# A change to a kernel

A Trainium2 kernel in raw Bass. Each change is traced through the code before it is run; then its result is given, and at the end why.

## The inputs

From the reference program:

~~~python
D_MODEL = 1024
BATCH = 1
SEQ = 256
DEPTH = 2
HEAD_DIM = 64
ROT_DIM = HEAD_DIM // 4
ROPE_THETA = 500000.0
A_HEADS = D_MODEL // HEAD_DIM
A_KV_HEADS = 4
A_GROUP = A_HEADS // A_KV_HEADS
CMP_BLOCK = 32
CMP_STRIDE = 16
CMP_HID = 256
SLC_BLOCK = 64
N_SEL = 16
NSA_WIN = 512
Q_BLOCK = 128
A_Q = A_HEADS * HEAD_DIM
A_KV = A_KV_HEADS * HEAD_DIM
A_SPLITS = tuple(A_Q + i * A_KV for i in range(7))
A_IN = A_Q + 6 * A_KV + 3 * A_HEADS
B_HEADS = D_MODEL // HEAD_DIM
B_KV_HEADS = 2
B_GROUP = B_HEADS // B_KV_HEADS
SWA_WIN = 128
SWA_BLOCK = 128
B_Q = B_HEADS * HEAD_DIM
B_KV = B_KV_HEADS * HEAD_DIM
D_FF = 2816
N_EXPERTS = 8
TOP_K = 2
D_FF_EXPERT = 3584
MOE_BLOCK = 128
N_A_LAYERS = DEPTH // 2
N_B_LAYERS = DEPTH - N_A_LAYERS
N_DENSE = (DEPTH + 1) // 2
N_MOE = DEPTH // 2
ALPHA = (2 * DEPTH) ** 0.25
BETA = (8 * DEPTH) ** -0.25
LN_EPS = 1e-5
NEG = -1e30
FORCE = 1e9
kernel_name = "yoco_nsa_swa_sink_moe_deepnorm"
_drawn_inputs = setup_inputs
def setup_inputs(seed: int = 0) -> dict:
    key = jax.random.key(seed)
    ks = jax.random.split(key, 20)
    f32 = jnp.float32
    nrm = lambda k, shape, s: jax.random.normal(k, shape, f32) * s
    return {
        "x": nrm(ks[0], (BATCH, SEQ, D_MODEL), 1.0),
        "positions": jnp.arange(SEQ, dtype=jnp.int32)[None, :] + jax.random.randint(ks[1], (BATCH, 1), 0, 4096, dtype=jnp.int32),
        "w_in_a": nrm(ks[2], (N_A_LAYERS, D_MODEL, A_IN), D_MODEL ** -0.5),
        "w_out_a": nrm(ks[3], (N_A_LAYERS, A_Q, D_MODEL), BETA * A_Q ** -0.5),
        "cmp_pos": nrm(ks[4], (N_A_LAYERS, 2, CMP_BLOCK, HEAD_DIM), 0.1),
        "cmp_w1": nrm(ks[5], (N_A_LAYERS, 2, CMP_BLOCK * HEAD_DIM, CMP_HID), (CMP_BLOCK * HEAD_DIM) ** -0.5),
        "cmp_w2": nrm(ks[6], (N_A_LAYERS, 2, CMP_HID, HEAD_DIM), CMP_HID ** -0.5),
        "w_kv_shared": nrm(ks[7], (D_MODEL, 2 * B_KV), D_MODEL ** -0.5),
        "w_q_b": nrm(ks[8], (N_B_LAYERS, D_MODEL, B_Q), D_MODEL ** -0.5),
        "w_out_b": nrm(ks[9], (N_B_LAYERS, B_Q, D_MODEL), BETA * B_Q ** -0.5),
        "sinks_b": nrm(ks[10], (N_B_LAYERS, B_HEADS), 0.5),
        "ln_g": 1.0 + nrm(ks[11], (DEPTH, 2, D_MODEL), 0.02),
        "ln_b": nrm(ks[12], (DEPTH, 2, D_MODEL), 0.02),
        "dense_w_in": nrm(ks[13], (N_DENSE, D_MODEL, 2 * D_FF), D_MODEL ** -0.5),
        "dense_w_out": nrm(ks[14], (N_DENSE, D_FF, D_MODEL), BETA * D_FF ** -0.5),
        "moe_router": nrm(ks[15], (N_MOE, D_MODEL, N_EXPERTS), D_MODEL ** -0.5),
        "moe_w_in": nrm(ks[16], (N_MOE, N_EXPERTS, D_MODEL, 2 * D_FF_EXPERT), D_MODEL ** -0.5),
        "moe_w_out": nrm(ks[17], (N_MOE, N_EXPERTS, D_FF_EXPERT, D_MODEL), BETA * D_FF_EXPERT ** -0.5),
    }
def setup_inputs(seed=0):
    import zlib
    import numpy as np
    out = dict(_drawn_inputs(seed))
    spreads = {}
    factors = {'cmp_pos': 3.519, 'sinks_b': 8.0}
    for name, (base, spread) in spreads.items():
        noise = np.random.default_rng([zlib.crc32(name.encode()), seed]).standard_normal(out[name].shape)
        drawn = base * np.exp(spread * noise) if base else spread * noise
        out[name] = __import__('jax').numpy.asarray(drawn.astype(out[name].dtype))
    for name, factor in factors.items():
        out[name] = (out[name] * factor).astype(out[name].dtype)
    return out
~~~

## The kernel

This version passes the check below. Parts that the changes do not touch are left out, as marked.

~~~python
from contextlib import ExitStack
import concourse.bass as bass
from concourse import mybir
from concourse.bass import ds
F32 = mybir.dt.float32
F32R = mybir.dt.float32r
BF16 = mybir.dt.bfloat16
I32 = mybir.dt.int32
ALU = mybir.AluOpType
ACT = mybir.ActivationFunctionType
X = mybir.AxisListType.X
P = 128
SEQ, D, HD = 256, 1024, 64
NT = SEQ // P
DC = D // P
ROT = HD // 4
ROPE_THETA = 500000.0
A_IN, A_KV = 2608, 256
CMP_STRIDE, CMP_HID = 16, 256
# ... lines 20 to 28 left out
UNIT = 2048
RING = 7
SPLITS = 3
# ... lines 32 to 81 left out
JOBS_A = attention_jobs(("cmp", "slc", "win"))
# ... lines 83 to 90 left out
def decoder_kernel(nc, x, positions, w_in_a, w_out_a, cmp_pos, cmp_w1, cmp_w2, w_kv_shared, w_q_b, w_out_b,
                   sinks_b, ln_g, ln_b, dense_w_in, dense_w_out, moe_router, moe_w_in, moe_w_out, out):
    ctx = ExitStack()
    with ctx:
        def sb(name, shape, dt=F32):
            return ctx.enter_context(nc.sbuf_tensor(name, shape, dt))
        def sem(name):
            return ctx.enter_context(nc.semaphore(name))
        ident = sb("ident", [P, P])
        identb = sb("identb", [P, P], BF16)
        onesb = sb("onesb", [P, P], BF16)
        earlier = sb("earlier", [P, P], BF16)
# ... lines 103 to 111 left out
        ang = sb("ang", [P, 3, NT, ROT // 2])
        cc = sb("cc", [P, NT, ROT])
        ss = sb("ss", [P, NT, ROT])
        rot1 = sb("rot1", [P, 8, ROT])
        rot2 = sb("rot2", [P, 8, ROT])
        posr = sb("posr", [16, 2, P])
        posT = sb("posT", [P, 2, 16])
        w2 = sb("w2", [P, 2, 2, 2, HD])
# ... lines 120 to 142 left out
        base = [-(-nc.sbuf_base // 64) * 64]
        def place(*parts):
            size = 0
            found = []
            for name, shape, dt in parts:
# ... lines 148 to 151 left out
                size = max(size, n)
            base[0] += size
            return found if len(found) > 1 else found[0]
        ring = place(("ring", [P, RING, UNIT], F32))
        wh = place(("wh", [P, SPLITS, UNIT], F32R))
        wl = place(("wl", [P, SPLITS, UNIT], F32R))
# ... lines 158 to 160 left out
        hTh = place(("hTh", [P, DC, SEQ], F32R))
        hTl = place(("hTl", [P, DC, SEQ], F32R))
# ... lines 163 to 176 left out
        kcT = room(5120, P)
        vs = room(5248, NT, 256)
        vw = room(5760, NT, 256)
        vc = room(6272, P)
# ... lines 181 to 183 left out
        hid = room(8448, 2, CMP_HID)
        hidT = room(8960, 2, 2, P)
# ... lines 186 to 200 left out
        bank = [ctx.enter_context(nc.psum_tensor(f"bank{i}", [P, 512], F32)) for i in range(8)]
        landed = [sem(f"landed{i}") for i in range(RING)]
        rounded = sem("rounded")
        split = sem("split")
        used = sem("used")
        x_landed = sem("x_landed")
# ... lines 207 to 212 stand in the diff
        trig_in = sem("trig_in")
        trig = sem("trig")
        turned = sem("turned")
        moved_a = sem("moved_a")
# ... lines 217 to 222 stand in the diff
        cmp_high = sem("cmp_high")
        cmp_low = sem("cmp_low")
        cmp_act = sem("cmp_act")
        cmp_kv = sem("cmp_kv")
        kc_ready = sem("kc_ready")
        vc_ready = sem("vc_ready")
# ... lines 229 to 277 left out
        def start_item(sp, n):
            kind, c, k = ITEMS[n]
            sig = landed[n % RING]
            slot = ring[:, n % RING, :]
# ... lines 282 to 291 left out
            elif kind in ("out_a", "out_b"):
                for b in range(2):
                    dst = slot[b * HD:(b + 1) * HD, :].rearrange("p (r n) -> p r n", r=4)
                    cols = slice(512 * c, 512 * c + 512)
                    src = out_a[b, :, k, :, cols] if kind == "out_a" else out_b[b, :, 4 * k:4 * k + 4, cols]
                    sp.dma_start(dst, src).then_inc(sig, 16)
# ... lines 298 to 302 left out
            elif kind == "kv":
# ... lines 304 to 307 left out
        def size_of(n):
            return DC * 48 if ITEMS[n][:2] == ("in_a", 5) else UNIT
        BEFORE = [32 * sum(1 for n in range(N_FIRST) if n % RING == s) for s in range(RING)]
        def expert_landed(eng, i, k):
            s = (N_FIRST + k) % RING
            nth = sum(1 for j in range(k + 1) if (N_FIRST + j) % RING == s)
            eng.wait_ge(landed[s], BEFORE[s] + 16 * nth + 16 * (PER_EXPERT // RING) * i)
        def expert_used(eng, i, k):
            eng.wait_ge(used, N_FIRST + k + 1 + PER_EXPERT * i)
        def moved(eng, n):
            if n >= 0:
                mine = [m for m in range(n + 1) if MOVER[m] == MOVER[n]]
                eng.wait_ge(moved_v if MOVER[n] == "v" else moved_a, len(mine))
        T_X = 0
        T_A = T_X + 4
        first_a = [T_A + sum(TURNS[p[0]] for p in PROJ_A[:j]) for j in range(len(PROJ_A) + 1)]
        T_HID = first_a[-1]
        T_JA = T_HID + 1
        T_H1 = T_JA + len(JOBS_A)
        T_H2 = T_H1 + 4
        T_B = T_H2 + 4
        first_b = [T_B + sum(TURNS[p[0]] for p in PROJ_B[:j]) for j in range(len(PROJ_B) + 1)]
        T_JB = first_b[-1]
# ... lines 331 to 338 stand in the diff
            sp.wait_ge(x_landed, 16)
            for n in range(N_FIRST):
                if n >= RING:
                    sp.wait_ge(split, n - RING + 1)
                start_item(sp, n)
            def expert_item(i, k, expert):
                kind, f, half = EXPERT[k]
                s = (N_FIRST + k) % RING
                sp.wait_ge(split, N_FIRST + k - RING + 1 + PER_EXPERT * i)
                if kind == "o":
                    src = e_out[ds(expert, 1), :, 4 * f + 2 * half:4 * f + 2 * half + 2, :]
                    dst = ring[:, s, :].rearrange("p (c n) -> p c n", c=2)
                else:
                    at = (kind == "u") * FFE + 512 * f
                    src = e_in[ds(expert, 1), :, 4 * half:4 * half + 4, at:at + 512]
                    dst = ring[:, s, :].rearrange("p (c n) -> p c n", c=4)
                sp.dma_start(dst, src.rearrange("e p c n -> (e p) c n")).then_inc(landed[s], 16)
            for k in range(PER_EXPERT):
                if k == RING:
# ... lines 358 to 367 left out
        def _(pool):
            n = [0]
            def step(ins):
                n[0] += 1
                ins.then_inc(consts_step, 1)
                pool.wait_ge(consts_step, n[0])
# ... lines 374 to 379 stand in the diff
            step(pool.memset(causal[:, :, :], 0.0))
            step(pool.memset(window[:, :, :], 0.0))
            for m in (causal, window):
                step(pool.affine_select(out=m[:, 1, :], in_=m[:, 1, :], compare_op=ALU.is_ge, fill=NEG, base=0,
                                        pattern=[[-1, P]], channel_multiplier=1))
            step(pool.affine_select(out=window[:, 0, :], in_=window[:, 0, :], compare_op=ALU.is_ge, fill=NEG, base=-1,
                                    pattern=[[1, P]], channel_multiplier=-1))
            step(pool.memset(cmpmask[:, :, :, :], NEG))
            for tt in range(NT):
                for g in range(4):
                    part = cmpmask[:, tt, g, 16 * g:16 * g + 16]
                    step(pool.memset(part, 0.0))
                    step(pool.affine_select(out=part, in_=part, compare_op=ALU.is_ge, fill=NEG,
                                            base=P * tt - (2 * CMP_STRIDE - 1), pattern=[[-CMP_STRIDE, 16]],
                                            channel_multiplier=1))
            step(pool.memset(seen[:, :], 1.0))
            step(pool.affine_select(out=seen[:, 0:1], in_=seen[:, 0:1], compare_op=ALU.is_ge, fill=0.0,
                                    base=-(2 * CMP_STRIDE - 1), pattern=[[0, 1]], channel_multiplier=1))
            step(pool.memset(onesb[:, :], 1.0))
            step(pool.affine_select(out=earlier[:, :], in_=onesb[:, :], compare_op=ALU.is_ge, fill=0.0, base=-1,
                                    pattern=[[1, P]], channel_multiplier=-1))
            step(pool.iota(slots[:, :], [[1, P]], base=0, channel_multiplier=0, allow_small_or_imprecise_dtypes=True))
            step(pool.iota(order[:, :, :], [[0, NT], [-1, NE]], base=NE, channel_multiplier=0,
                           allow_small_or_imprecise_dtypes=True))
            step(pool.memset(cmp_in[:, :, :, :], 0.0))
            pool.memset(slotx[:, :, 16:17], -1.0).then_inc(consts, 1)
            pool.memset(gatex[:, :, 16:17], 0.0).then_inc(consts, 1)
        @block.scalar
        def _(act_e):
            act_e.dma_start(h[:, :, :], x[0].rearrange("(t p) d -> p t d", p=P)).then_inc(x_landed, 16)
            act_e.dma_start(pos_i[:, :], positions[0].rearrange("(t p) -> p t", p=P),
                            allow_slow_non_contiguous=True).then_inc(pos_landed, 16)
            act_e.dma_start(posr[:, :, :], cmp_pos[0].rearrange("v (j a) d -> j v (a d)", a=2)).then_inc(small_landed, 16)
            for kv in range(2):
                for twice in range(2):
                    act_e.dma_start(w2[:, kv, :, twice, :], cmp_w2[0, kv].rearrange("(c p) d -> p c d", p=P))\
                         .then_inc(small_landed, 16)
            act_e.dma_start(router[:, :, :], moe_router[0].rearrange("(c p) e -> p c e", p=P),
                            allow_slow_non_contiguous=True).then_inc(small_landed, 16)
            act_e.dma_start(sink[:, :], sinks_b[0:1, :].to_broadcast([P, 16])).then_inc(small_landed, 16)
            def load_norm(k):
# ... lines 421 to 429 stand in the diff
                    act_e.wait_ge(landed[n % RING], 32 * (n // RING + 1))
                    if n >= SPLITS:
                        act_e.wait_ge(used, n - SPLITS + 1)
                    size = size_of(n)
                    act_e.activation(wh[:, n % SPLITS, 0:size], ring[:, n % RING, 0:size], ACT.Copy).then_inc(rounded, 1)
                n_round[0] = max(n_round[0], upto)
            def turn_h(first):
                for n in range(4):
# ... lines 438 to 449 stand in the diff
                src = bank[j % 4]
                s = stage[:, j % 2, :]
                if j >= 2:
                    act_e.wait_ge(turned, nturn[j - 1])
                if kind == "cmpkv":
                    act_e.activation(s.rearrange("p (g a d) -> p g a d", g=8, a=2)[:, :, 0, :],
                                     src[:, :].rearrange("p (g d) -> p g d", g=8), ACT.Copy).then_inc(staged_a, 1)
                elif kind in ("slckv", "winkv", "kv"):
                    nk = w // 2
                    v = vw if kind == "winkv" else vs
                    act_e.activation(v[:, tt, 0:nk], src[:, nk:w], ACT.Copy)
                    act_e.activation(s[:, 0:nk].rearrange("p (g d) -> p g d", d=HD)[:, :, ROT:],
                                     src[:, 0:nk].rearrange("p (g d) -> p g d", d=HD)[:, :, ROT:], ACT.Copy)\
                         .then_inc(staged_a, 1)
                elif kind == "gate":
                    act_e.activation(gates[:, tt, :], src[:, 0:48], ACT.Sigmoid).then_inc(staged_a, 1)
                elif kind in ("q0", "q1"):
                    act_e.activation(s[:, 0:512].rearrange("p (r b d) -> p b r d", r=4, b=2),
                                     src[:, :].rearrange("p (b r d) -> p b r d", b=2, r=4), ACT.Copy)\
                         .then_inc(staged_a, 1)
                else:
                    b = int(kind[-1])
                    act_e.activation(s.rearrange("p (r b d) -> p b r d", r=8, b=2)[:, b, :, ROT:],
                                     src[:, :].rearrange("p (r d) -> p r d", r=8)[:, :, ROT:], ACT.Copy)\
                         .then_inc(staged_a, 1)
            def take_turned(j, proj, first):
                for t, n in enumerate(range(first[j], first[j + 1])):
                    if n % 2 == 0:
                        copy_projection(act_e, n, proj[j], t)
# ... lines 479 to 485 stand in the diff
                    lo = 1 if tt == 0 else 0
                    act_e.activation(kcvT[64:128, t, :, tt * P + lo - 1:tt * P + P - 1],
                                     src[64:128, :].rearrange("p (g n) -> p g n", g=4)[:, :, lo:], ACT.Copy)\
                         .then_inc(moved_a, 1)
                elif kind in ("slckv", "winkv"):
                    act_e.activation((ksT if kind == "slckv" else kwT)[:, :, cols],
                                     src[:, 0:256].rearrange("p (g n) -> p g n", g=2), ACT.Copy).then_inc(moved_a, 1)
                elif kind in ("q0", "q1"):
                    pb = int(kind[-1])
                    act_e.activation((qrT if t else qT)[:, 4 * pb:4 * pb + 4, cols],
                                     src[:, :].rearrange("p (g n) -> p g n", g=4), ACT.Copy).then_inc(moved_a, 1)
                elif kind == "kv":
                    act_e.activation(ksT[:, 0, cols], src[:, 0:P], ACT.Copy).then_inc(moved_a, 1)
                else:
                    act_e.activation(qrT[:, 4 * t:4 * t + 4, cols],
                                     src[:, :].rearrange("p (g n) -> p g n", g=4), ACT.Copy).then_inc(moved_a, 1)
            def projections(proj, base, first, last):
                for m in range(len(last) + 1):
                    if m < len(last):
                        split_weights(last[m] + SPLITS)
                    if m >= 1:
                        for tt in range(NT):
                            take_turned(NT * (m - 1) + tt, proj, first)
                    if m < len(last):
                        for tt in range(NT):
                            stage_part(NT * m + tt, proj, base, first, last)
                    if m == 1 and proj is PROJ_A:
                        act_e.wait_ge(cmp_sum, 1)
                        act_e.activation(cmp_h[:, :, :, :], cmp_in, ACT.Copy).then_inc(cmp_high, 1)
            projections(PROJ_A, 0, first_a, LAST_A)
# ... lines 516 to 522 stand in the diff
            if T_HID % 2 == 0:
# ... lines 524 to 533 stand in the diff
                    if i < len(jobs):
                        _, pb, b, tt, h0, nh, w, _, _ = jobs[i]
                        act_e.wait_ge(shifted, base + i + 1)
                        if i >= 3:
                            act_e.wait_ge(turned, first + i - 2)
# ... lines 539 to 545 left out
                    if 2 <= i < len(jobs) + 2 and (first + i - 2) % 2 == 0:
                        n = first + i - 2
                        act_e.wait_ge(turned, n + 1)
                        if i >= 4:
                            act_e.wait_ge(summed, base + i - 3)
                        act_e.activation(pT[:, n % 2, :], bank[4 + n % 2][:, :], ACT.Copy).then_inc(moved_a, 1)
                    if i >= 4:
                        _, pb, b, tt, _, _, _, _, closes = jobs[i - 4]
                        if closes:
                            act_e.wait_ge(summed, base + i - 3)
                            act_e.activation(hTh[b * 64:b * 64 + 64, 4 * pb:4 * pb + 4, tt * P:tt * P + P],
                                             bank[6 + accs % 2][b * 64:b * 64 + 64, :].rearrange("p (r n) -> p r n", r=4),
                                             ACT.Copy).then_inc(heads_high, 1)
# ... lines 559 to 568 left out
            split_weights(n_out + SPLITS)
            norm_part(0)
            turn_h(T_H1)
            split_weights(n_out + SPLITS + 1)
            for c in range(N_DENSE + 1):
                if c < N_DENSE:
                    n = AT["dense_in"] + 2 * c
                    split_weights(n + 1 + SPLITS)
# ... lines 577 to 580 left out
                if c >= 1:
                    act_e.wait_ge(act_ready, c)
                    act_e.activation(actTh[:, 2 * c - 2:2 * c, :],
                                     silu[:, (c - 1) % 2, :].rearrange("p (a n) -> p a n", a=2), ACT.Copy)\
                         .then_inc(act_high, 1)
            n_down = AT["dense_out"] + N_DENSE - 1
            split_weights(n_down + SPLITS)
            norm_part(1)
            turn_h(T_H2)
# ... lines 590 to 592 left out
            attention(JOBS_B, len(JOBS_A), T_JB, 8, True)
            split_weights(N_FIRST)
            def split_expert(i, k):
                expert_landed(act_e, i, k)
                expert_used(act_e, i, k - SPLITS)
                n = N_FIRST + k
                act_e.activation(wh[:, n % SPLITS, :], ring[:, n % RING, :], ACT.Copy).then_inc(rounded, 1)
            norm_part(2)
            turn_h(T_H3)
            act_e.wait_ge(gap_ready, 1)
            act_e.activation(top[:, 5, :, :], top[:, 4, :, :], ACT.Exp).then_inc(gap_exp, 1)
            def take_rows(value):
                act_e.wait_ge(e_rows, value)
                for q in range(2):
                    ins = act_e.activation(xgTh[:, 4 * q:4 * q + 4, :],
                                           bank[2 + q][:, :].rearrange("p (c n) -> p c n", c=4), ACT.Copy)
                ins.then_inc(e_rows_high, 1)
            def expert_step(i):
                for k in range(PER_EXPERT):
                    for what, f in EXPERT_WORK.get(k, ()):
# ... lines 613 to 616 left out
                        elif what == "turn":
                            act_e.wait_ge(e_turned, i * FT + f + 2)
                            act_e.activation(eactTh[:, f % 2, :, :],
                                             bank[4 + f % 2][:, :].rearrange("p (c n) -> p c n", c=4), ACT.Copy)\
                                 .then_inc(e_high, 1)
                        elif what == "y":
                            expert_used(act_e, i, -1)
                            act_e.activation(ysb[:, 0:512], bank[6][:, :], ACT.Copy).then_inc(e_y_a, 1)
# ... lines 625 to 633 left out
            act_e.activation(ysb[:, 0:512], bank[6][:, :], ACT.Copy).then_inc(e_y_a, 1)
# ... lines 635 to 638 left out
        def _(pe):
            def ready(n):
                pe.wait_ge(split, n + 1)
            def part(n, tile, size=UNIT):
                return tile[:, n % SPLITS, 0:size]
            def product(out_, lhs, rhs, start, stop):
                (lh, ll), (rh, rl) = lhs, rhs
                pe.matmul(out_, lh, rh, start=start, stop=False, skip_group_check=True)
                pe.matmul(out_, ll, rh, start=False, stop=False, skip_group_check=True)
                return pe.matmul(out_, lh, rl, start=False, stop=stop, skip_group_check=True)
# ... lines 649 to 656 stand in the diff
                    ins = pe.transpose(b[:, at:at + rows], src, ident[0:rows, 0:rows])
                    at += rows
                ins.then_inc(turned, 1)
            def turn_h(first):
# ... lines 661 to 678 stand in the diff
                    ready(n)
                    wts = both(n, depth, DC * w if w < 256 else UNIT)
                    for tt in range(NT):
                        for c in range(depth):
                            cc_ = (n - first_item) * depth + c
                            lhs = [t[:, cc_, tt * P:tt * P + P] for t in (hTh, hTl)]
                            ins = product(bank[(NT * m + tt) % 4][:, 0:w], lhs, [t[:, c, :] for t in wts],
                                          cc_ == 0, cc_ == DC - 1)
                    ins.then_inc(used, 1)
            def turn_projection(j, proj, base, first):
                kind, _, tt, w = proj[j]
                pe.wait_ge(staged_a, base + j + 1)
                pe.wait_ge(staged_v, base + j + 1)
                s = stage[:, j % 2, :]
                if kind == "cmpkv":
                    for kv in range(2):
                        turn(first[j] + kv, [s[:, (4 * kv + g) * P:(4 * kv + g + 1) * P] for g in range(4)])
                elif kind in ("slckv", "winkv"):
                    turn(first[j], [s[:, g * P:(g + 1) * P] for g in range(2)])
                elif kind in ("q0", "q1"):
                    for t in range(2):
                        turn(first[j] + t, [s[:, 512 * t + r * P:512 * t + (r + 1) * P] for r in range(4)])
                elif kind == "kv":
                    turn(first[j], [s[:, 0:P]])
                elif kind == "qb1":
                    for t in range(2):
                        turn(first[j] + t, [s[:, (4 * t + r) * P:(4 * t + r + 1) * P] for r in range(4)])
            def projections(proj, base, first, last):
                for m in range(len(last) + 1):
                    if m < len(last):
                        project(m, proj, base, last)
                    if m >= 1:
                        for tt in range(NT):
                            turn_projection(NT * (m - 1) + tt, proj, base, first)
            projections(PROJ_A, 0, first_a, LAST_A)
            pe.wait_ge(cmp_low, 1)
            for kv in range(2):
                for k in range(2):
                    n = AT["cmp"] + 2 * kv + k
# ... lines 718 to 724 stand in the diff
            pe.wait_ge(cmp_act, 1)
# ... lines 726 to 735 stand in the diff
                accs = acc_base
                for i in range(len(jobs) + 3):
                    if i < len(jobs):
                        br, pb, b, tt, h0, nh, w, _, _ = jobs[i]
                        if base + i >= 4:
                            pe.wait_ge(expd, base + i - 3)
# ... lines 742 to 750 left out
                        half = slice(64 * b, 64 * b + 64)
                        keys = {"cmp": kcT[half, :], "slc": ksT[half, pb, 0:w], "win": kwT[half, pb, 0:w],
# ... lines 753 to 757 left out
                    if 2 <= i < len(jobs) + 2:
                        pe.wait_ge(normed, base + i - 1)
                        turn(first + i - 2, [ex[:, (i - 2) % 3, c * P:c * P + P] for c in range(4)])
                    if i >= 3:
                        br, pb, b, tt, h0, nh, w, opens, closes = jobs[i - 3]
                        n = first + i - 3
                        moved(pe, n)
# ... lines 765 to 767 left out
                        v = {"cmp": vc, "slc": vs, "win": vw, "swa": vs}[br]
                        cols = slice(0, P) if br in ("cmp", "swa") else slice(P * pb, P * pb + P)
# ... lines 770 to 781 left out
            def mix_out(n0, heads):
                pe.wait_ge(heads_out, heads)
                for half in range(2):
                    for k in range(2):
# ... lines 786 to 788 left out
                        for tt in range(NT):
                            for r in range(4):
                                lhs = [t[:, 4 * k + r, tt * P:tt * P + P] for t in (hTh, hTl)]
# ... lines 792 to 798 left out
            pe.wait_ge(kc_ready, 1)
            pe.wait_ge(vc_ready, 1)
# ... lines 801 to 873 left out
            pe.sem_inc(e_turned, 1)
            pe.sem_inc(e_putT, 1)
            gather(1)
            with pe.Fori(0, steps) as i:
                for k, (kind, f, half) in enumerate(EXPERT):
# ... lines 879 to 885 left out
                    pe.wait_ge(split, n + 1 + PER_EXPERT * i)
                    if kind == "o":
                        wts = both(n, 2)
                        for j in range(2):
                            for side in range(2):
                                ins = product(bank[6 + side][:, :],
# ... lines 892 to 894 left out
                    else:
                        wts = both(n, 4)
                        for c in range(4):
                            ins = product(bank[2 * (f % 2) + (kind == "u")][:, :],
# ... lines 899 to 904 left out
                    if k in TURN_AFTER:
# ... lines 906 to 911 left out
                        for j in range(4):
                            ins = pe.transpose(bank[4 + t % 2][:, j * P:j * P + P], act[:, t % 2, j * P:j * P + P],
                                               ident[:, :])
                        ins.then_inc(e_turned, 1)
                        if t == FT - 1:
                            pe.wait_ge(e_put, i + 1)
                            for tt in range(NT):
                                ins = pe.transpose(bank[5][:, tt * P:tt * P + P], put[:, tt, :], ident[:, :])
# ... lines 920 to 923 left out
        @block.vector
        def _(dve):
            n_step = [0]
            def step(ins):
# ... lines 928 to 933 stand in the diff
            for tt in range(NT):
                step(dve.tensor_scalar(ang[:, 0, tt, :], freq[:, :], pos_f[:, tt:tt + 1], None, ALU.mult))
            a, turns, r = ang[:, 0, :, :], ang[:, 1, :, :], ang[:, 2, :, :]
            step(dve.tensor_scalar(turns, a, 0.15915494309189535, 12582912.0, ALU.mult, ALU.add))
            step(dve.tensor_scalar(turns, turns, 12582912.0, None, ALU.subtract))
# ... lines 939 to 941 left out
            step(dve.tensor_scalar(r, turns, -1.0, None, ALU.mult))
            step(dve.tensor_tensor(r, turns, r, ALU.max))
            dve.tensor_scalar(r, r, -1.0, 1.5707963267948966, ALU.mult, ALU.add).then_inc(trig_in, 1)
            dve.wait_ge(trig, 2)
# ... lines 946 to 976 stand in the diff
                s = ss[:, tt, :].rearrange("p (a n) -> p a n", a=1).to_broadcast(wide)
                dve.tensor_tensor(rot1[:, 0:heads, :], src, c, ALU.mult)
                step(dve.tensor_tensor(rot2[:, 0:heads, :], src, s, ALU.mult))
                dve.tensor_tensor(dst[..., 0:8], rot1_of(dst, heads, 0), rot2_of(dst, heads, 8), ALU.add)
# ... lines 981 to 987 left out
            def stage_part(j, proj, base, nturn):
                kind, _, tt, w = proj[j]
                if j >= 1:
                    dve.wait_ge(staged_v, base + j)
                dve.wait_ge(staged_a, base + j + 1)
                src = bank[j % 4]
# ... lines 994 to 996 left out
                if kind == "cmpkv":
                    dve.tensor_copy(s.rearrange("p (g a d) -> p g a d", g=8, a=2)[:, :, 1, :],
                                    src[:, :].rearrange("p (g d) -> p g d", g=8)).then_inc(staged_v, 1)
                elif kind in ("slckv", "winkv", "kv"):
                    nk = w // 2
                    rotate(src[:, 0:nk].rearrange("p (g d) -> p g d", d=HD)[:, :, 0:ROT],
# ... lines 1003 to 1007 left out
                elif kind in ("q0", "q1"):
                    dst = s[:, 512:1024].rearrange("p (r b d) -> p b r d", r=4, b=2)
                    dve.tensor_copy(dst[:, :, :, ROT:],
                                    src[:, :].rearrange("p (b r d) -> p b r d", b=2, r=4)[:, :, :, ROT:])
                    rotate(src[:, :].rearrange("p (r d) -> p r d", r=8)[:, :, 0:ROT], dst[:, :, :, 0:ROT], tt, 8)\
                        .then_inc(staged_v, 1)
                else:
                    b = int(kind[-1])
                    rotate(src[:, :].rearrange("p (r d) -> p r d", r=8)[:, :, 0:ROT],
                           s.rearrange("p (r b d) -> p b r d", r=8, b=2)[:, b, :, 0:ROT], tt, 8).then_inc(staged_v, 1)
            def take_turned(j, proj, first):
                kind, _, tt, _ = proj[j]
                cols = slice(tt * P, tt * P + P)
                for t, n in enumerate(range(first[j], first[j + 1])):
# ... lines 1022 to 1028 stand in the diff
                        dve.tensor_copy(kcvT[0:64, t, :, cols], four[0:64])
                        ins = dve.tensor_copy(kcvT[64:128, t, :, tt * P + lo - 1:tt * P + P - 1], four[64:128, :, lo:])
                    elif kind in ("slckv", "winkv"):
                        ins = dve.tensor_copy((ksT if kind == "slckv" else kwT)[:, :, cols],
                                              src[:, 0:256].rearrange("p (g n) -> p g n", g=2))
# ... lines 1034 to 1036 left out
                    elif kind == "kv":
                        ins = dve.tensor_copy(ksT[:, 0, cols], src[:, 0:P])
                    else:
                        ins = dve.tensor_copy(qrT[:, 4 * t:4 * t + 4, cols], four)
                    ins.then_inc(moved_v, 1)
            def build_cmp_in():
                moved(dve, first_a[2] - 1)
                moved(dve, first_a[2] - 2)
                for kv in range(2):
                    for g in range(4):
                        by_row = kcvT[:, kv, g, :].rearrange("p (n s two) -> p s n two", s=8, two=2)[:, :, :, 0]
                        for upper in range(2):
                            pos = posT[:, kv, 8 * upper:8 * upper + 8].rearrange("p (j n) -> p j n", n=1)\
                                .to_broadcast([P, 8, N_CMP])
                            ins = dve.tensor_tensor(cmp_in[:, kv, 8 * upper:8 * upper + 8, 16 * g:16 * g + N_CMP],
                                                    by_row[:, :, upper:upper + N_CMP], pos, ALU.add)
                ins.then_inc(cmp_sum, 1)
            def projections(proj, base, first, last):
                for m in range(len(last) + 1):
                    if m < len(last):
                        split_weights(last[m] + SPLITS)
                    if m >= 1:
                        for tt in range(NT):
                            take_turned(NT * (m - 1) + tt, proj, first)
                    if m < len(last):
                        for tt in range(NT):
                            stage_part(NT * m + tt, proj, base, first)
                    if proj is PROJ_A:
                        if m == 1:
                            build_cmp_in()
                        if m == 2:
                            dve.wait_ge(cmp_high, 1)
                            dve.tensor_tensor(cmp_l[:, :, :, :], cmp_in, cmp_h[:, :, :, :].bitcast(F32), ALU.subtract)\
                               .then_inc(cmp_low, 1)
            projections(PROJ_A, 0, first_a, LAST_A)
            split_weights(AT["cmp"] + 3 + SPLITS + 1)
            if T_HID % 2:
# ... lines 1074 to 1083 stand in the diff
                        br, pb, b, tt, h0, nh, w, _, _ = jobs[i]
                        dve.wait_ge(scored, base + i + 1)
                        step(dve.tensor_reduce(mx[:, i % 4, 0:nh], bank[i % 4][:, :].rearrange("p (k n) -> p k n", k=nh),
                                               X, ALU.max))
                        if swa:
# ... lines 1089 to 1096 left out
                    if 1 <= i <= len(jobs):
                        br, pb, b, tt, h0, nh, w, _, _ = jobs[i - 1]
                        m = (i - 1) % 4
                        dve.wait_ge(expd, base + i)
# ... lines 1101 to 1109 left out
                    if 2 <= i < len(jobs) + 2 and (first + i - 2) % 2:
                        n = first + i - 2
                        dve.wait_ge(turned, n + 1)
                        if i >= 4:
                            dve.wait_ge(summed, base + i - 3)
                        dve.tensor_copy(pT[:, 1, :], bank[5][:, :]).then_inc(moved_v, 1)
                    if i >= 4 and jobs[i - 4][8]:
# ... lines 1117 to 1119 left out
                        there = (slice(64 * b, 64 * b + 64), slice(4 * pb, 4 * pb + 4), slice(tt * P, tt * P + P))
                        dve.tensor_tensor(hTl[there], bank[6 + (heads - 1) % 2][64 * b:64 * b + 64, :]
                                          .rearrange("p (r n) -> p r n", r=4), hTh[there].bitcast(F32), ALU.subtract)\
                           .then_inc(heads_out, 1)
            def norm(k, ready):
# ... lines 1125 to 1130 left out
                for tt in range(NT):
                    dve.wait_ge(std_ready, NT * k + tt + 1)
                    step(dve.reciprocal(std[:, tt, 1:2], std[:, tt, 0:1]))
                    step(dve.tensor_scalar(pre[:, tt, :], pre[:, tt, :], mv[:, tt, 0:1], std[:, tt, 1:2],
                                           ALU.subtract, ALU.mult))
# ... lines 1136 to 1153 left out
            for c in range(N_DENSE + 1):
# ... lines 1155 to 1161 left out
                if c >= 1:
                    dve.wait_ge(act_high, c)
                    there = (slice(None), slice(2 * c - 2, 2 * c), slice(None))
                    dve.tensor_tensor(actTl[there], silu[:, (c - 1) % 2, :].rearrange("p (a n) -> p a n", a=2),
                                      actTh[there].bitcast(F32), ALU.subtract).then_inc(act_low, 1)
# ... lines 1167 to 1199 left out
            dve.tensor_tensor(gap, m2, m1, ALU.subtract).then_inc(gap_ready, 1)
# ... lines 1201 to 1225 left out
            def take_rows(value):
                dve.wait_ge(e_rows_high, value)
                for q in range(2):
                    there = (slice(None), slice(4 * q, 4 * q + 4), slice(None))
# ... lines 1230 to 1242 left out
            dve.sem_inc(e_act, 1)
# ... lines 1244 to 1247 left out
            with dve.Fori(0, steps) as i:
                for k in range(PER_EXPERT):
                    for what, f in EXPERT_WORK.get(k, ()):
# ... lines 1251 to 1256 left out
                        elif what == "turn":
                            dve.wait_ge(e_high, i * FT + f + 1)
                            dve.tensor_tensor(eactTl[:, f % 2, :, :], bank[4 + f % 2][:, :].rearrange("p (c n) -> p c n", c=4),
                                              eactTh[:, f % 2, :, :].bitcast(F32), ALU.subtract).then_inc(e_low, 1)
# ... lines 1261 to 1278 left out
                    dve.wait_ge(rounded, n + 1 + PER_EXPERT * i)
                    dve.tensor_tensor(wl[:, n % SPLITS, :], ring[:, n % RING, :], wh[:, n % SPLITS, :].bitcast(F32),
                                      ALU.subtract).then_inc(split, 1)
# ... lines 1282 to 1303 left out
~~~

## The check

Each version is built for the chip and then run in the instruction-level simulator with its race detector on. The run must end, and the outputs must be finite and agree with the reference within bounds. A version can fail by a data race, a semaphore race, a deadlock, NaN or inf, wrong values, a read of memory that it has not written, or a refusal by the build. The simulator fills memory that was never written with NaN and refuses most reads of bytes that still belong to an earlier tile.

## Change 1, to the kernel above

~~~diff
--- before.py
+++ after.py
@@ -207,6 +207,7 @@
         pos_landed = sem("pos_landed")
         small_landed = sem("small_landed")
         ln_landed = sem("ln_landed")
+        ident_ready = sem("ident_ready")
         consts = sem("consts")
         consts_step = sem("consts_step")
         dve_step = sem("dve_step")
@@ -217,6 +218,7 @@
         moved_v = sem("moved_v")
         high = sem("high")
         post = sem("post")
+        post_moved = sem("post_moved")
         staged_a = sem("staged_a")
         staged_v = sem("staged_v")
         cmp_sum = sem("cmp_sum")
@@ -331,8 +333,10 @@
         T_H3 = T_JB + len(JOBS_B)
         T_END = T_H3 + 4
         MOVER = ["v" if n % 2 else "a" for n in range(T_END)]
-        for first in (T_X, T_H1, T_H2, T_H3):
+        TBANK = [4 + n % 4 if n < T_HID or T_B <= n < T_JB else 4 + n % 2 for n in range(T_END)]
+        for first, b in ((T_X, 4), (T_H1, 4), (T_H2, 0), (T_H3, 4)):
             MOVER[first:first + 4] = "vvvv"
+            TBANK[first:first + 4] = range(b, b + 4)
         block = ctx.enter_context(nc.Block())
         @block.sync
         def _(sp):
@@ -374,6 +378,7 @@
             step(pool.memset(ident[:, :], 0.0))
             step(pool.affine_select(out=ident[:, :], in_=ident[:, :], compare_op=ALU.not_equal, fill=1.0, base=0,
                                     pattern=[[-1, P]], channel_multiplier=1))
+            pool.sem_inc(ident_ready, 1)
             step(pool.tensor_copy(identb[:, :], ident[:, :]))
             for j in range(ROT // 2):
                 step(pool.memset(freq[:, j:j + 1], float(ROPE_THETA ** (-2.0 * j / ROT))))
@@ -421,9 +426,6 @@
                 for part, src in enumerate((ln_g, ln_b)):
                     act_e.dma_start(lnp[:, part, :], src[k // 2, k % 2:k % 2 + 1, :].to_broadcast([P, D]))\
                          .then_inc(ln_landed, 16)
-            act_e.wait_ge(trig_in, 1)
-            act_e.activation(ss[:, :, 0:8], ang[:, 1, :, :], ACT.Sin).then_inc(trig, 1)
-            act_e.activation(cc[:, :, 0:8], ang[:, 2, :, :], ACT.Sin).then_inc(trig, 1)
             n_round = [0]
             def split_weights(upto):
                 for n in range(n_round[0], upto):
@@ -438,12 +440,15 @@
                     tt, q = n // 2, n % 2
                     act_e.wait_ge(turned, first + n + 1)
                     act_e.activation(hTh[:, 4 * q:4 * q + 4, tt * P:tt * P + P],
-                                     bank[4 + (first + n) % 2][:, :].rearrange("p (c n) -> p c n", c=4), ACT.Copy)\
+                                     bank[TBANK[first + n]][:, :].rearrange("p (c n) -> p c n", c=4), ACT.Copy)\
                          .then_inc(high, 1)
+            turn_h(T_X)
+            split_weights(SPLITS)
+            act_e.wait_ge(trig_in, 1)
+            act_e.activation(ss[:, :, 0:8], ang[:, 1, :, :], ACT.Sin).then_inc(trig, 1)
+            act_e.activation(cc[:, :, 0:8], ang[:, 2, :, :], ACT.Sin).then_inc(trig, 1)
             act_e.wait_ge(small_landed, 16 * 7)
             act_e.activation(routerh[:, :, :], router[:, :, :], ACT.Copy).then_inc(router_high, 1)
-            split_weights(SPLITS)
-            turn_h(T_X)
             def stage_part(j, proj, base, nturn, last):
                 kind, _, tt, w = proj[j]
                 act_e.wait_ge(used, last[j // NT] + 1)
@@ -479,7 +484,7 @@
             def copy_projection(eng, n, p, t):
                 kind, _, tt, _ = p
                 eng.wait_ge(turned, n + 1)
-                src = bank[4 + n % 2]
+                src = bank[TBANK[n]]
                 cols = slice(tt * P, tt * P + P)
                 if kind == "cmpkv":
                     act_e.activation(kcvT[0:64, t, :, cols], src[0:64, :].rearrange("p (g n) -> p g n", g=4), ACT.Copy)
@@ -516,7 +521,7 @@
             n_cmp = AT["cmp"] + 3
             split_weights(n_cmp + SPLITS)
             act_e.wait_ge(used, n_cmp + 1)
-            act_e.activation(hid[0:64, :, :].rearrange("p a b -> p (a b)"), bank[6][0:64, :], ACT.Gelu_apprx_tanh)\
+            act_e.activation(hid[0:64, :, :].rearrange("p a b -> p (a b)"), bank[0][0:64, :], ACT.Gelu_apprx_tanh)\
                  .then_inc(cmp_act, 1)
             load_norm(0)
             split_weights(n_cmp + SPLITS + 1)
@@ -524,10 +529,10 @@
                 act_e.wait_ge(turned, T_HID + 1)
                 for twice in range(2):
                     ins = act_e.activation(hidT.rearrange("p a c n -> p (a c) n")[:, :, 64 * twice:64 * twice + 64],
-                                           bank[4][:, 0:256].rearrange("p (g n) -> p g n", g=4), ACT.Copy)
+                                           bank[TBANK[T_HID]][:, 0:256].rearrange("p (g n) -> p g n", g=4), ACT.Copy)
                 ins.then_inc(moved_a, 1)
             act_e.wait_ge(cmp_kv, 1)
-            act_e.activation(kcT, bank[7][:, 0:P], ACT.Copy).then_inc(kc_ready, 1)
+            act_e.activation(kcT, bank[1][:, 0:P], ACT.Copy).then_inc(kc_ready, 1)
             def attention(jobs, base, first, acc_base, swa):
                 accs = acc_base
                 for i in range(len(jobs) + 4):
@@ -649,8 +654,10 @@
             def both(n, depth, size=UNIT):
                 return [part(n, tile, size).rearrange("p (c n) -> p c n", c=depth) for tile in (wh, wl)]
             def turn(n, sources):
-                moved(pe, n - 2)
-                b = bank[4 + n % 2]
+                before = [m for m in range(n) if TBANK[m] == TBANK[n]]
+                if before:
+                    moved(pe, before[-1])
+                b = bank[TBANK[n]]
                 at = 0
                 for src in sources:
                     rows, cols = src.shape[0], 1
@@ -661,18 +668,20 @@
                 for n in range(4):
                     tt, q = n // 2, n % 2
                     turn(first + n, [h[:, tt, (4 * q + c) * P:(4 * q + c + 1) * P] for c in range(4)])
-            pe.wait_ge(consts, 2)
+            pe.wait_ge(ident_ready, 1)
+            pe.wait_ge(x_landed, 16)
+            turn_h(T_X)
             pe.wait_ge(small_landed, 16 * 7)
             for kv in range(2):
-                ins = pe.transpose(bank[7][:, 16 * kv:16 * kv + 16], posr[:, kv, :], ident[0:16, 0:16])
+                ins = pe.transpose(bank[3][:, 16 * kv:16 * kv + 16], posr[:, kv, :], ident[0:16, 0:16])
             ins.then_inc(post, 1)
-            pe.wait_ge(x_landed, 16)
-            turn_h(T_X)
             moved(pe, T_X + 3)
             def project(m, proj, base, last):
                 _, _, _, w = proj[NT * m]
                 first_item = (last[m - 1] if m else last[0] - (1 if w == 512 else 0) - 1) + 1
                 depth = 4 if w == 512 else DC
+                if base + NT * m == NT:
+                    pe.wait_ge(post_moved, 1)
                 if base + NT * m >= 4:
                     pe.wait_ge(staged_v, base + NT * m - 2)
                 for n in range(first_item, last[m] + 1):
@@ -718,7 +727,7 @@
                     ready(n)
                     wts = both(n, 8)
                     for j in range(8):
-                        ins = product(bank[6][0:64, 256 * kv:256 * kv + 256],
+                        ins = product(bank[0][0:64, 256 * kv:256 * kv + 256],
                                       [t[:, kv, 8 * k + j, :] for t in (cmp_h, cmp_l)], [t[:, j, :] for t in wts],
                                       (k == 0 and j == 0), (k == 1 and j == 7))
                     ins.then_inc(used, 1)
@@ -726,10 +735,10 @@
             turn(T_HID, [hid[0:64, kv, c * P:c * P + P] for kv in range(2) for c in range(2)])
             moved(pe, T_HID)
             for c in range(2):
-                pe.matmul(bank[7][:, 0:P], w2[:, 0, c, :, :].rearrange("p a d -> p (a d)"), hidT[:, 0, c, :],
+                pe.matmul(bank[1][:, 0:P], w2[:, 0, c, :, :].rearrange("p a d -> p (a d)"), hidT[:, 0, c, :],
                           start=(c == 0), stop=(c == 1))
             for c in range(2):
-                ins = pe.matmul(bank[7][:, P:2 * P], hidT[:, 1, c, :], w2[:, 1, c, :, :].rearrange("p a d -> p (a d)"),
+                ins = pe.matmul(bank[1][:, P:2 * P], hidT[:, 1, c, :], w2[:, 1, c, :, :].rearrange("p a d -> p (a d)"),
                                 start=(c == 0), stop=(c == 1))
             ins.then_inc(cmp_kv, 1)
             def attention(jobs, base, first, acc_base):
@@ -928,6 +937,25 @@
                 n_step[0] += 1
                 ins.then_inc(dve_step, 1)
                 dve.wait_ge(dve_step, n_step[0])
+            n_split = [0]
+            def split_weights(upto):
+                for n in range(n_split[0], upto):
+                    dve.wait_ge(rounded, n + 1)
+                    size = size_of(n)
+                    dve.tensor_tensor(wl[:, n % SPLITS, 0:size], ring[:, n % RING, 0:size],
+                                      wh[:, n % SPLITS, 0:size].bitcast(F32), ALU.subtract).then_inc(split, 1)
+                n_split[0] = max(n_split[0], upto)
+            n_high = [0]
+            def turn_h(first):
+                for n in range(4):
+                    tt, q = n // 2, n % 2
+                    n_high[0] += 1
+                    dve.wait_ge(high, n_high[0])
+                    there = (slice(None), slice(4 * q, 4 * q + 4), slice(tt * P, tt * P + P))
+                    dve.tensor_tensor(hTl[there], bank[TBANK[first + n]][:, :].rearrange("p (c n) -> p c n", c=4),
+                                      hTh[there].bitcast(F32), ALU.subtract).then_inc(moved_v, 1)
+            turn_h(T_X)
+            split_weights(SPLITS)
             dve.wait_ge(pos_landed, 16)
             dve.wait_ge(consts, 2)
             step(dve.tensor_copy(pos_f[:, :], pos_i[:, :]))
@@ -946,31 +974,12 @@
             dve.tensor_copy(cc[:, :, 8:16], cc[:, :, 0:8])
             step(dve.tensor_scalar(ss[:, :, 8:16], ss[:, :, 0:8], -1.0, None, ALU.mult))
             dve.wait_ge(post, 1)
-            dve.tensor_copy(posT[:, :, :], bank[7][:, 0:32].rearrange("p (v j) -> p v j", v=2))
+            dve.tensor_copy(posT[:, :, :], bank[3][:, 0:32].rearrange("p (v j) -> p v j", v=2)).then_inc(post_moved, 1)
             dve.wait_ge(small_landed, 16 * 7)
             step(dve.tensor_scalar(nsink[:, :], sink[:, :], -1.0, None, ALU.mult))
             dve.wait_ge(router_high, 1)
             dve.tensor_tensor(routerl[:, :, :], router[:, :, :], routerh[:, :, :].bitcast(F32), ALU.subtract)\
                .then_inc(router_low, 1)
-            n_split = [0]
-            def split_weights(upto):
-                for n in range(n_split[0], upto):
-                    dve.wait_ge(rounded, n + 1)
-                    size = size_of(n)
-                    dve.tensor_tensor(wl[:, n % SPLITS, 0:size], ring[:, n % RING, 0:size],
-                                      wh[:, n % SPLITS, 0:size].bitcast(F32), ALU.subtract).then_inc(split, 1)
-                n_split[0] = max(n_split[0], upto)
-            n_high = [0]
-            def turn_h(first):
-                for n in range(4):
-                    tt, q = n // 2, n % 2
-                    n_high[0] += 1
-                    dve.wait_ge(high, n_high[0])
-                    there = (slice(None), slice(4 * q, 4 * q + 4), slice(tt * P, tt * P + P))
-                    dve.tensor_tensor(hTl[there], bank[4 + (first + n) % 2][:, :].rearrange("p (c n) -> p c n", c=4),
-                                      hTh[there].bitcast(F32), ALU.subtract).then_inc(moved_v, 1)
-            split_weights(SPLITS)
-            turn_h(T_X)
             def rotate(src, dst, tt, heads):
                 wide = [P, heads, ROT]
                 c = cc[:, tt, :].rearrange("p (a n) -> p a n", a=1).to_broadcast(wide)
@@ -1022,7 +1031,7 @@
                     if n % 2 == 0:
                         continue
                     dve.wait_ge(turned, n + 1)
-                    src = bank[5]
+                    src = bank[TBANK[n]]
                     four = src[:, :].rearrange("p (g n) -> p g n", g=4)
                     if kind == "cmpkv":
                         lo = 1 if tt == 0 else 0
@@ -1074,10 +1083,10 @@
                 dve.wait_ge(turned, T_HID + 1)
                 for twice in range(2):
                     ins = dve.tensor_copy(hidT.rearrange("p a c n -> p (a c) n")[:, :, 64 * twice:64 * twice + 64],
-                                          bank[5][:, 0:256].rearrange("p (g n) -> p g n", g=4))
+                                          bank[TBANK[T_HID]][:, 0:256].rearrange("p (g n) -> p g n", g=4))
                 ins.then_inc(moved_v, 1)
             dve.wait_ge(kc_ready, 1)
-            dve.tensor_copy(vc, bank[7][:, P:2 * P]).then_inc(vc_ready, 1)
+            dve.tensor_copy(vc, bank[1][:, P:2 * P]).then_inc(vc_ready, 1)
             def attention(jobs, base, first, swa, heads):
                 for i in range(len(jobs) + 4):
                     if i < len(jobs):
~~~

### Trace

1. The diff in order.
- Semaphores `ident_ready` and `post_moved` are added.
- `TBANK` gives each turn `n` a PSUM bank: `4 + n % 4` in the projection phases, `4 + n % 2` elsewhere, and four distinct banks for each `turn_h` (T_X, T_H1 and T_H3 on 4..7, T_H2 on 0..3).
- Pool adds `sem_inc(ident_ready, 1)`.
- ACT runs `turn_h(T_X)` and `split_weights(SPLITS)` before the Sin pair and the router copy. Gelu reads bank 0, kcT reads bank 1, and the copies use TBANK.
- PE `turn` waits on the previous user of its bank. The `consts` wait goes, posr turns into bank 3, `project` gains the `post_moved` wait, and the cmp products use banks 0 and 1.
- DVE moves `split_weights` and `turn_h` up, posT reads bank 3, `vc` reads bank 1, and the copies use TBANK.

2. Is `ident` complete when PE reads it? Pool's `step` on the `affine_select` waits on `consts_step` before `pool.sem_inc(ident_ready, 1)` issues. The increment is a sequencer act, but that wait already covers completion. PE waits `ident_ready` 1 and `x_landed` 16 before the first transpose, which reads `h` and `ident`.

3. The removed `pe.wait_ge(consts, 2)` also covered `identb`, `onesb` and `earlier`. Does any later PE read lose its order? DVE still does `dve.wait_ge(consts, 2)` before `pos_f`, and its posT copy, later in program order, raises `post_moved`. PE waits for that in project m=1, before any attention or routing product. Between the removal and that wait PE uses `ident`, `posr`, `h` and the weights, each under its own wait. Order survives by that path.

4. Start-up, by queue.
- PE turns 0..3 go to banks 4, 5, 6, 7; `before` is empty for each.
- ACT waits `turned` 1..4 and raises `high`; DVE waits `high` 1..4 and raises `moved_v` to 4. So ACT and DVE read one bank in turn, and PE is by then on a different bank.
- ACT then rounds items 0..2 after `landed` 32 each; SP starts them after `x_landed`. DVE's `split_weights(3)` waits `rounded` 1..3, all raised before ACT's `trig_in` wait.
- DVE then waits `pos_landed` and `consts` and raises `trig_in`; ACT raises `trig` to 2; DVE goes on to `post`.
- PE raises `post` after `small_landed` 112 (1 + 4 + 1 + 1 DMAs of 16), with no need of DVE's trig work. No cycle appears.

5. Are the moved DVE helpers defined before use? Both bodies use `size_of`, `TBANK`, `rounded`, `high` and `split`, all from outside the block, and both stand above their first call.

6. Bank 3 for posr: who else writes it first? Project m=0 writes banks 0 and 1; m=1 writes banks 2 and 3. The condition `base + NT * m == NT` is 0 + 2 == 2 at m=1 of A, so PE waits `post_moved` 1 there. PROJ_B starts from a later base, since `staged_a` counts on, so it does not meet the condition. Could that wait starve? DVE's posT copy needs `post` and `trig`, neither of which depends on m=1 products.

7. Projection turns of A. With cmpkv 2 turns, slckv and winkv 1 each, q0 and q1 2 each over NT=2, indices are 4..19 and T_HID is 20 (the TURNS table is left out; this follows `turn_projection`). Turn 4: bank 4, before = 0, `moved_v` >= 1. Turn 8: bank 4, before = 4, mover a, `moved_a` >= 1. Turn 19: bank 7, before = 15, mover v. Readers use `bank[TBANK[n]]` on both engines. The counts stay sound because each mover increments in index order. Stage reuse is still held by ACT's `turned` wait on `nturn[j - 1]`.

8. Cmp product in bank 0: are its old readers finished? With 12 projections, j=8 read bank 0 and j=9 bank 1. The final `turn_projection` calls wait `staged_a` and `staged_v` up to the last j, and DVE's staging follows ACT's, so both reads are done. Gelu reads bank 0 after `used`; PE waits `cmp_act` before turn 20, and so before scores reach bank 0.

9. Bank 1: kcT is copied by ACT after `cmp_kv`; DVE copies `vc` after `kc_ready`, so the two reads are serial. PE's `kc_ready` and `vc_ready` waits stand before the attention work. The two start groups run one after the other, so the second clearing of has_written bits hurts nothing.

10. Turn 20: TBANK is 4, before = 16, and `moved(pe, 20)` then waits all ACT moves to 20, turn 18 in bank 6 included. Turn 19 in bank 7 is DVE's; `vc_ready` follows it on DVE's queue, which the Trainium skill calls strict FIFO. So accumulators in banks 6 and 7 start clear of the old readers. The hard-coded `bank[4 + n % 2]` and `bank[5]` in attention equal TBANK there.

11. Attention B: the last PROJ_B turns may use bank 6 or 7, and the old `n - 2` wait is weaker now. Could an accumulator overwrite bank 6 while ACT still copies it? PE's first accumulation is at i=3, after `normed` for job 0. DVE raises that after `expd`, and ACT's exp comes after all its projection copies in the queue. DVE's own copies precede `normed` too. Both movers are covered without the left-out lines.

12. T_H2 in banks 0..3: no earlier turn uses them, so `turn` adds no wait. The dense work's bank assignment is left out. The turns read the normalized `h`, which needs the dense output, hence the consumed gate and up results. PE's `turn_h` has no wait per half, so the hidden wait must cover all of `h`. PROJ_B then writes banks 0 and 1 and needs every `hTl` part, written by the very DVE instructions that read banks 0..3; the exact wait is left out.

13. T_H1 and T_H3 in 4..7: the attention accumulators in 6 and 7 are read before `heads_out`, which `mix_out` waits for, and `h` depends on `mix_out`. Dense and router products need all of `hTl`, so they follow the DVE reads of those banks. Exact waits there are again left out.

14. Weighing: no printed line opens a race, cycle or unwritten read. The riskiest new access is the accumulator in bank 6 or 7 after four-bank turns; it is closed by `pe.wait_ge(normed, base + i - 1)` behind `expd`, and in A by `moved(pe, T_HID)` as well. Bank 3 is closed by `pe.wait_ge(post_moved, 1)`. What remains is the unseen dense and mixing banks. The forecast is a pass.

Verdict before the run: it passes the check (chance of passing: 88 in 100).

### Result

The version passed the check.

## Why change 1 passed

A near version failed with a data race:

~~~text
PsumBankConflict: PSUM bank conflict (core 0): Activation READ(bank6) and the earlier PE WRITE(bank6) both use PSUM bank 6, partitions 0-31, and nothing orders them: the earlier instruction is PE instruction #377 and engine Activation is only synchronized with PE instructions through #358.
Prior Instruction I-2214 :  PE Matmult out=[dt.float32@bank6_set:[[512, 64], [1, 256]]] in=[dt.float32r@wl_51_set+5120:[[6144, 128], [1, 256]], dt.float32r@cmp_h_56_set+256:[[2048, 128], [1, 64]]] start_tensor_calc=False stop_tensor_calc=False tile_size=(128, 64) tile_position=(0, 0) 
[cut]
~~~

From that version to this one (the hunks that bear on the fault; 4 others are left out):

~~~diff
--- before.py
+++ after.py
@@ -728,5 +728,5 @@
                     wts = both(n, 8)
                     for j in range(8):
-                        ins = product(bank[6][0:64, 256 * kv:256 * kv + 256],
+                        ins = product(bank[0][0:64, 256 * kv:256 * kv + 256],
                                       [t[:, kv, 8 * k + j, :] for t in (cmp_h, cmp_l)], [t[:, j, :] for t in wts],
                                       (k == 0 and j == 0), (k == 1 and j == 7))
~~~

The change lets projection turns rotate over banks 4 to 7: `4 + n % 4 if n < T_HID`. Before it, `bank[4 + n % 2]` kept every projection turn in banks 4 and 5, which left banks 6 and 7 free for the compression products.

The last projection turns are 18 in bank 6, copied by ACT, and 19 in bank 7, copied by DVE. After them PE waits only for `pe.wait_ge(cmp_low, 1)` and `ready(n)` before the first compression product. Neither wait shows that turn 18 has been copied.

The near version still wrote `bank[6][0:64, ...]` there. Its message names that PE write and an unordered ACT read of bank 6; the read is likely the copy of turn 18. The bank check, which the PSUM page also states as a rule, decides it.

This version writes `bank[0]`. Its last readers staged projection 8, and `pe.wait_ge(staged_a, base + j + 1)` with its `staged_v` twin, run up to projection 11, show that both have finished.

The K and V products move to `bank[1]` likewise. In bank 7 they would have come after turn 19, which DVE copies. `moved(pe, T_HID)` counts only ACT's moves, but `ready(n)` for the later compression items waits on splits that DVE likely issues after that copy, so bank 7 was likely ordered as well (not run).

On a chip. No chip run of this version is shown, and a pass in the simulator leaves that open.

The trace in hindsight. Step 8 decided it: it asked whether the old readers of bank 0 had finished and closed that with the staging waits of the last projections. Its counts hold: 12 projections put 8 in bank 0 and 9 in bank 1, and T_HID is 4 + 16 = 20. Step 14 placed the greatest risk on the attention accumulators; the near run broke earlier, at the compression product, which step 8 covers. Steps 12 and 13 rested partly on left-out waits, and the turn counts in step 7 on a left-out table; the pass settles those doubts for the simulator only.

To carry over. When a rotation over PSUM banks is widened, list every other product that writes the added banks, and check that a wait on the last reader of the bank stands before it on PE; a wait for the product's own inputs need not be one.
